# A change to a kernel

A Trainium2 kernel in Tile. Each change is traced through the code before it is run; then its result is given, and at the end why.

## The inputs

From the reference program:

~~~python
D_MODEL = 1024
BATCH = 1
SEQ = 512
DEPTH = 2
DEC_BATCH = 1
DEC_SEQ = 256
PAST_LEN = 128
HEAD_DIM = 64
A_WIDTH = D_MODEL // 2
A_HEADS = A_WIDTH // HEAD_DIM
B_WIDTH = D_MODEL - A_WIDTH
IN_AB = 3 * A_WIDTH + 3 * B_WIDTH
DILATED_BRANCHES = ((128, 1), (512, 4), (2048, 16))
CONV_WIDTH = 3
ROPE_THETA = 500000.0
ROPE_DIM = HEAD_DIM // 4
RWKV_HEAD = 64
RWKV_HEADS = D_MODEL // RWKV_HEAD
DECAY_LORA = 64
AAA_LORA = 64
GATE_LORA = 128
GN_EPS = 64e-5
N_MEM = 256
CA_HEADS = 4
CA_HEAD_DIM = D_MODEL // CA_HEADS
FF_RAW = -(-8 * D_MODEL // 3)
D_FF = -(-FF_RAW // 256) * 256
N_EVEN = (DEPTH + 1) // 2
N_ODD = DEPTH // 2
RMS_EPS = 1e-6
NEG_INF = -1e30
kernel_name = 'hybrid_dilated_conv_rwkv7_encoder'
~~~

The reference program's inputs, by name, type and shape:

~~~text
x_prompt: float32 [1, 512, 1024]
x_sample: float32 [1, 256, 1024]
mem_prompt: float32 [1, 256, 1024]
mem_sample: float32 [1, 256, 1024]
norm_mix: float32 [2, 1024]
norm_cross: float32 [2, 1024]
norm_mem: float32 [2, 1024]
norm_ffn: float32 [2, 1024]
norm_final: float32 [1024]
ab_w_in: float32 [1, 1024, 3072]
ab_w_out: float32 [1, 1024, 1024]
ab_conv: float32 [1, 3, 512]
rw_mu: float32 [1, 6, 1024]
rw_wr: float32 [1, 1024, 1024]
rw_wk: float32 [1, 1024, 1024]
rw_wv: float32 [1, 1024, 1024]
rw_wo: float32 [1, 1024, 1024]
rw_w0: float32 [1, 2, 1024]
rw_w1: float32 [1, 2, 1024, 64]
rw_w2: float32 [1, 2, 64, 1024]
rw_a0: float32 [1, 2, 1024]
rw_a1: float32 [1, 2, 1024, 64]
rw_a2: float32 [1, 2, 64, 1024]
rw_g1: float32 [1, 1024, 128]
rw_g2: float32 [1, 128, 1024]
rw_kk: float32 [1, 1024]
rw_ka: float32 [1, 1024]
rw_rk: float32 [1, 16, 64]
rw_lnx_w: float32 [1, 1024]
rw_lnx_b: float32 [1, 1024]
ca_wq: float32 [2, 1024, 1024]
ca_wkv: float32 [2, 1024, 2048]
ca_wo: float32 [2, 1024, 1024]
ffn_wgu: float32 [2, 1024, 5632]
ffn_wdown: float32 [2, 2816, 1024]
~~~

## The kernel

This version passes the check below. Parts that the changes do not touch are left out, as marked.

~~~python
import copy
import itertools
from contextlib import ExitStack, contextmanager
import concourse.bass as bass
import concourse.tile as tile
from concourse import mybir
from concourse.masks import make_identity
F32 = mybir.dt.float32
F32R = mybir.dt.float32r
I32 = mybir.dt.int32
AF = mybir.ActivationFunctionType
OP = mybir.AluOpType
AX = mybir.AxisListType
PSUM = bass.MemoryType.PSUM
D = 1024
KT = 8
SP, SS = 512, 256
T = SP + SS
SEQS = ((0, SP), (SP, T))
NMEM = 256
DFF = 2816
RMS_EPS = 1e-6
NBIG = 4
FILL = ([1.2, 1.2] + [1.05] * 3 + [1.] * 3, [.9] * 2 + [1.] * 3 + [.5, 0.])
PIECE = {256: 2, 512: 1, 768: 8}
EARLY = 8
LATE = ((8, 16), (16, 22))
LAST = ((0, 8), (8, 16), (16, 20), (20, 22))
class Net:
    def __init__(self, ctx, tc, a, xs=None):
        self.ctx, self.tc, self.nc, self.a = ctx, tc, tc.nc, a
        nc = self.nc
        pool = lambda name, bufs=1, **kw: ctx.enter_context(tc.tile_pool(name=name, bufs=bufs, **kw))
        self.cst = pool("cst")
        self.tp = pool("tp", 2)
        self.W, self.seqs = T, SEQS
        self.slots, self.wide = None, False
        self.open_x()
        self.nmm = 2
        self.open_dense()
    def big(self, name):
        pool, n = self.bigs
        tag, n = ("t", n) if self.slots else ("i", self.small) if name in ("xi", "kvr", "e", "tab") else ("t", n)
        return pool.tile([128, self.W], F32, name=name, tag=tag, bufs=n)
    def at(self, n):
        f = copy.copy(self)
        f.W, f.seqs = n, ((0, n),)
        return f
    def sm(self, *shape):
        n = 1
        for s in shape:
            n *= s
        t = self.psm.tile([128, 512], F32, name="sm" if self.psm is not self.pmm else "mm")[:, :n]
        return t if len(shape) == 1 else t.rearrange("p (a b) -> p a b", b=shape[-1])
    def open_x(self, side="right"):
        self.res = self.tc.tile_pool(name="res", bufs=1, side=side, reuse_waits="tile")
        pool = self.res.__enter__()
        self.xt = pool.tile([128, KT, T], F32, name="x")
        self.x = [self.xt[:, m, :] for m in range(KT)]
    def save_x(self, to, q):
        s0, s1 = SEQS[q]
        for m in range(KT):
            self.nc.sync.dma_start(to[q][m], self.x[m][:, s0:s1])
    def of(self, q):
        s0, s1 = SEQS[q]
        f = self.at(s1 - s0)
        f.x = [x[:, s0:s1] for x in self.x]
        return f
    def normed_of(self, q):
        s0, s1 = SEQS[q]
        xs, rstd = self.normed
        return [(h[:, s0:s1], l[:, s0:s1]) for h, l in xs], rstd[:, s0:s1]
    def close_x(self):
        self.res.__exit__(None, None, None)
        self.x = None
    def open_dense(self, small=3):
        self.dn = ExitStack()
        pool = lambda name, bufs=1, **kw: self.dn.enter_context(self.tc.tile_pool(name=name, bufs=bufs, reuse_waits="tile", **kw))
        self.wp = pool("wp", 2)
        self.xsp = pool("xsp")
        self.nrm = pool("nrm")
        self.bigs, self.small = (pool("bigs"), NBIG), small
        self.open_psum()
    def open_psum(self):
        self.pd = ExitStack()
        pool = lambda name, bufs: self.pd.enter_context(self.tc.tile_pool(name=name, bufs=bufs, space=PSUM, reuse_waits="tile"))
        self.pmm = pool("pmm", self.nmm)
        self.psm = pool("psm", 2)
    def close_dense(self):
        self.pd.close()
        self.dn.close()
    @contextmanager
    def phase(self, name="ph"):
        with self.tc.tile_pool(name=name, bufs=1, reuse_waits="tile") as p:
            old, self.ph = getattr(self, "ph", None), p
            yield p
            self.ph = old
    def consts(self):
        nc, a = self.nc, self.a
        self.ident = self.cst.tile([128, 128], F32, name="ident")
        make_identity(nc, self.ident)
        self.ones = self.cst.tile([128, 1], F32, name="ones")
        nc.vector.memset(self.ones, 1.0)
        self.mhalf = self.cst.tile([128, 16], F32, name="mhalf")
        nc.vector.memset(self.mhalf, -0.5)
        self.col = param_columns()
        n = sum(VECTORS.values())
        self.par = self.cst.tile([128, n], F32, name="par")
        nc.sync.dma_start(self.par, a["par"])
        self.mu = self.cst.tile([128, 2, 48], F32, name="mu")
        m = self.par[:, self.col["rw_mu"]:self.col["rw_mu"] + 48]
        nc.gpsimd.tensor_scalar(self.mu[:, 0], m, -1.0, 1.0, op0=OP.mult, op1=OP.add)
        nc.gpsimd.tensor_scalar(self.mu[:, 1], m, 0.5, None, op0=OP.mult)
    def p(self, name, i, m):
        c = self.col[name] + i * 8 + m
        return self.par[:, c:c + 1]
    def load_x(self, srcs):
        self.first = {}
        for h in range(0, KT, 2):
            if h in (2, 4):
                self.first[256 * (4 - h)] = next(self.wcols(self.a["ab_w_in"][0], 0, 8, 256 * (4 - h), 128))
            for src, (s0, s1) in zip(srcs, SEQS):
                self.nc.sync.dma_start(self.xt[:, h:h + 2, s0:s1], src[h * 128:(h + 2) * 128, :].rearrange("(k p) t -> p k t", p=128))
    def rsqrt(self, v, n, eps, scale):
        w = self.tp.tile([128, 16], F32, name="rs_w")
        self.nc.vector.tensor_scalar(w[:, :n], v, scale, eps, op0=OP.mult, op1=OP.add)
        return self.rsqrt_of(w, n)
    def rsqrt_of(self, w, n):
        y = self.tp.tile([128, 16], F32, name="rs_y")
        self.nc.gpsimd.tensor_tensor(y[:, :n], w[:, :n], self.mhalf[:, :n], op=OP.pow)
        return y
    def spread(self, y, n):
        nc = self.nc
        bc = self.big("bc").rearrange("p (t c) -> p t c", c=128)
        nc.vector.tensor_copy(bc[:, :n], y[:, :n].unsqueeze(2).to_broadcast([128, n, 128]))
        w = self.W if self.slots else max(self.W, SP)
        r = self.nrm.tile([128, w], F32, name="rstd" if w > SP else "rstd5", bufs=1)[:, :self.W]
        for t0 in range(0, n, 4):
            k = min(4, n - t0)
            ps = self.sm(k * 128)
            for t in range(k):
# ... lines 142 to 144 left out
    def square(self, m, x, acc=None, quick=False):
        nc = self.nc
        if m == 0:
            acc = self.nrm.tile([128, self.W], F32, name="acc", bufs=1)
            nc.scalar.activation(acc, x, AF.Square)
        else:
            sq = self.big("sq")
            nc.scalar.activation(sq, x, AF.Square)
            if quick and m == KT - 1:
                return acc, sq
            nc.gpsimd.tensor_add(acc, acc, sq)
        return acc
    def rstd(self, acc, spread=True):
        nc, n = self.nc, self.W // 128
        ps = self.sm(8)
        acc = acc if type(acc) is tuple else (acc,)
        for t in range(n):
            for i, s in enumerate(acc):
                nc.tensor.matmul(ps[:, t:t + 1], lhsT=s[:, t * 128:(t + 1) * 128], rhs=self.ones,
                                 start=i == 0, stop=i == len(acc) - 1)
        y = self.rsqrt(ps[:, :n], n, RMS_EPS, 1.0 / D)
        return self.spread(y, n) if spread else y
    def pair(self, tag="xs", bufs=16):
        if not self.slots:
            pool = self.xsp if tag == "xs" else self.ph
            return [pool.tile([128, self.W], F32R, name=tag, bufs=bufs) for _ in range(2)]
        if self.W > 256:
            return [self.slot(n)[:, :512].bitcast(F32R) for n in "ab"]
        t = self.slot("b").bitcast(F32R)
        return t[:, :256], t[:, 256:512]
    def slot(self, n):
        return self.slots.tile([128, 514], F32, name="f" + n, bufs=8)
    def split(self, src, g=None, tag="xs", bufs=16):
        nc = self.nc
        hi, lo = self.pair(tag, bufs)
        if g is None:
            nc.scalar.copy(hi, src)
            nc.vector.tensor_sub(lo, src, hi.bitcast(F32))
        else:
            nc.scalar.activation(hi, src, AF.Copy, scale=g)
            nc.vector.scalar_tensor_tensor(lo, src, g, hi.bitcast(F32), op0=OP.mult, op1=OP.subtract)
        return hi, lo
    def norm_in(self, name, l):
        out, ps = [], None
        for m in range(KT):
            out.append(self.split(self.x[m], self.p(name, l, m)))
            ps = self.square(m, self.x[m], ps)
        return out, ps
    def kept(self, key, nk):
        if key not in self.lows:
            self.lows[key] = self.lowd.tile([128, nk, 128], F32, name="low%d" % len(self.lows))
        return self.lows[key]
    def wcols(self, w, r0, nk, c0, n, keep=None):
        if self.slots:
            t = self.wtiles([([w[r0:r0 + nk * 128, j:j + 128]], nk) for j in range(c0, c0 + n, 128)])
            for j in range(c0, c0 + n, 128):
                yield t
            return
        nc = self.nc
        W = min(n, 2048 // nk // 128 * 128)
        cw = min(W, 1024 // nk // 128 * 128)
        for g0 in range(c0, c0 + n, W):
            g = min(W, c0 + n - g0)
            raw = self.wp.tile([128, nk, W], F32, name="wraw", bufs=2)
            nc.sync.dma_start(raw[:, :, :g], w[r0:r0 + nk * 128, g0:g0 + g].rearrange("(k p) c -> p k c", p=128))
            for j in range(0, g, cw):
                m = min(cw, g - j)
                hi = self.wp.tile([128, nk, cw], F32R, name="whi", bufs=2)
                lo = self.wp.tile([128, nk, cw], F32R, name="wlo", bufs=2)
                nc.scalar.copy(hi[:, :, :m], raw[:, :, j:j + m])
                nc.vector.tensor_sub(lo[:, :, :m], raw[:, :, j:j + m], hi[:, :, :m].bitcast(F32))
                for i in range(0, m, 128):
                    if keep:
                        nc.sync.dma_start(self.kept((*keep, (g0 + j + i) // 128), nk), lo[:, :, i:i + 128].bitcast(F32))
                    yield [(hi[:, k, i:i + 128], lo[:, k, i:i + 128]) for k in range(nk)]
    def wtiles(self, seq):
        nc = self.nc
        pool = self.slots or self.ph
        def load():
            for parts, nk, *scale in seq:
                for k0 in range(0, nk, 4):
                    n = min(4, nk - k0)
                    raw = (self.slot("a")[:, :512].rearrange("p (k c) -> p k c", c=128) if self.wide else
                           pool.tile([128, 4, 128], F32, name="traw", bufs=2))
                    c = 0
                    for w in parts:
                        e = c + w.shape[1]
                        nc.sync.dma_start(raw[:, :n, c:e], w[128 * k0:128 * (k0 + n), :].rearrange("(k p) c -> p k c", p=128))
                        c = e
                    lows = scale if scale and len(scale[0].shape) == 3 else ()
                    for f in () if lows else scale:
                        nc.vector.tensor_mul(raw[:, :n], raw[:, :n], f[:, k0:k0 + n].unsqueeze(2).to_broadcast([128, n, 128]))
                    hi = pool.tile([128, 4, 128], F32R, name="thi", bufs=3)
                    lo = pool.tile([128, 4, 128], F32R, name="tlo", bufs=3)
                    nc.scalar.copy(hi[:, :n], raw[:, :n])
                    if lows:
                        nc.sync.dma_start(lo[:, :n].bitcast(F32), lows[0][:, k0:k0 + n])
                    else:
                        (nc.gpsimd if self.slots else nc.vector).tensor_sub(lo[:, :n], raw[:, :n], hi[:, :n].bitcast(F32))
                    yield [(hi[:, k, :], lo[:, k, :]) for k in range(n)]
        it = load()
        cur = next(it, None)
        while cur:
            nxt = next(it, None)
            yield from cur
            cur = nxt
    def abreast(self, ws, xs):
        ps = [self.pmm.tile([128, self.W], F32, name="mm") for _ in ws]
        for k in range(KT):
            for t, w in zip(ps, ws):
                self.mm(t, w[k:k + 1], xs[k:k + 1], k == 0, k == KT - 1)
        return ps
    def mm(self, ps, w, xs, start=True, stop=True):
        for _ in self.mms(ps, w, xs, start, stop):
            pass
    def products(self, ps, pairs):
        for k, (a, b) in enumerate(pairs):
            for j, (u, v) in enumerate(((0, 0), (0, 1), (1, 0))):
                self.nc.tensor.matmul(ps, lhsT=a[u], rhs=b[v], start=k == 0 and j == 0, stop=k == len(pairs) - 1 and j == 2)
    def mms(self, ps, w, xs, start=True, stop=True):
        nc = self.nc
        n = len(xs) if type(xs) is list else KT
        for k in range(n):
            xh, xl = xs[k] if type(xs) is list else next(xs)
            wh, wl = w[k] if type(w) is list else next(w)
            for s0, s1 in self.seqs:
                nc.tensor.matmul(ps[:, s0:s1], lhsT=wh, rhs=xh[:, s0:s1], start=start and k == 0, stop=False)
                nc.tensor.matmul(ps[:, s0:s1], lhsT=wh, rhs=xl[:, s0:s1], start=False, stop=False)
                nc.tensor.matmul(ps[:, s0:s1], lhsT=wl, rhs=xh[:, s0:s1], start=False, stop=stop and k == n - 1)
            if (k + 1) % PIECE[self.W] == 0 and k + 1 < n:
                yield
    def ffn(self, l, given=None, groups=((0, 8), (8, 16), (16, 22)), keep=None, outs=None):
        nc = self.nc
        gu, dn = self.a["ffn_wgu"][l], self.a["ffn_wdown"][l]
        c = 128 * groups[0][0]
        low = ("gu",) if given else None
        pre = ahead(self.wcols(gu, 0, 8, c, 256, low), self.wcols(gu, 0, 8, DFF + c, 256, low))
        first = None
        if given:
            xs, rstd = given
        else:
            xs, acc = self.norm_in("norm_ffn", l)
            first = self.abreast([next(w) for w in pre], xs)
            rstd = self.rstd(acc)
            self.normed = xs, rstd
        for h0, h1 in groups:
            hid = []
            for j in range(h0, h1, 2):
                if j != groups[0][0]:
                    pre = [self.wcols(gu, 0, 8, j * 128, 256, low), self.wcols(gu, 0, 8, DFF + j * 128, 256, low)]
                wg, wu = pre
                for i in range(2):
                    pg, pu = first or (None, None)
                    if not first:
                        pg = self.pmm.tile([128, self.W], F32, name="mm")
                        self.mm(pg, next(wg), xs)
                    g = self.big("g")
                    nc.vector.tensor_mul(g, pg, rstd)
                    th = self.big("th")
                    nc.scalar.activation(th, g, AF.Tanh, scale=0.5)
                    if not first:
                        pu = self.pmm.tile([128, self.W], F32, name="mm")
                        self.mm(pu, next(wu), xs)
                    first = None
                    u = self.big("u")
                    nc.vector.scalar_tensor_tensor(u, pu, 0.5, rstd, op0=OP.mult, op1=OP.mult)
                    nc.vector.tensor_mul(u, u, g)
                    nc.vector.scalar_tensor_tensor(u, th, 1.0, u, op0=OP.add, op1=OP.mult)
                    if keep is None:
                        hid.append(self.split(u, tag="hid"))
                    else:
                        hid.append(self.at(SP).split(u[:, :SP], tag="hid"))
                        f = self.at(SS)
                        f.ph = self.hs
                        keep.append(f.split(u[:, SP:], tag="hs", bufs=2 * (h1 - h0)))
            if h1 == DFF // 128 and outs:
                self.ffn_end(l, hid, outs)
            else:
                (self if keep is None else self.of(0)).ffn_down(l, h0, hid, low and ("dn", h0))
    def ffn_down(self, l, h0, hid, low=None):
        n = len(hid)
        for m, w in enumerate(self.wcols(self.a["ffn_wdown"][l], h0 * 128, n, 0, D, low)):
            ps = self.pmm.tile([128, self.W], F32, name="mm")
            self.mm(ps, w, hid)
            self.nc.vector.tensor_add(self.x[m], self.x[m], ps)
    def ffn_small(self, l, x, hid, part, h):
# ... lines 331 to 333 left out
        xs, acc = self.norm_in("norm_ffn", l)
# ... lines 335 to 338 left out
        NH = DFF // 128
        ws = []
        for h0 in range(h, NH, 4):
            h1 = min(h0 + 4, NH)
            ws += [([gu[:, c:c + 128]], 8, self.lows["gu", c // 128]) for j in range(h0, h1) for c in (j * 128, DFF + j * 128)]
            g0 = max(g for g, _ in LATE if g <= h0)
            ws += [([dn[h0 * 128:h1 * 128, c:c + 128]], h1 - h0, self.lows["dn", g0, c // 128][:, h0 - g0:h1 - g0])
                   for c in range(0, D, 128)]
        ws = self.wtiles(ws)
        for h0 in range(h, NH, 4):
            h1 = min(h0 + 4, NH)
            for j in range(h0, h1):
                ps = self.pmm.tile([128, self.W], F32, name="mm")
# ... lines 352 to 359 left out
                ps = self.pmm.tile([128, self.W], F32, name="mm")
# ... lines 361 to 367 left out
            for m in range(KT):
                ps = self.pmm.tile([128, self.W], F32, name="mm")
# ... lines 370 to 389 left out
    def mem_kv(self, l):
# ... lines 391 to 393 left out
        for m in range(KT):
            t = self.slots.tile([128, 512], F32, name="traw", bufs=2) if self.slots else self.big("mst")
# ... lines 396 to 399 left out
        for m, w in enumerate(self.wcols(a["ca_wkv"][l], 0, 8, 0, 2 * D)):
            ps = self.pmm.tile([128, self.W], F32, name="mm")
# ... lines 402 to 412 left out
    def ca(self, l, kv):
        nc, a = self.nc, self.a
        KV = {}
        def load(h):
            for m in (2 * h, 2 * h + 1):
                for i, n in ((m, "K"), (KT + m, "V")):
                    t = self.at(512).big("kvr")
                    nc.sync.dma_start(t, self.kvd[l][i])
                    hl = [kv.tile([128, 512], F32R, name=n + s, bufs=2 if n == "K" else 3) for s in "hl"]
                    nc.scalar.copy(hl[0], t)
                    nc.gpsimd.tensor_sub(hl[1], t, hl[0].bitcast(F32))
                    KV[n, m] = hl
        wq, = ahead(self.wcols(a["ca_wq"][l], 0, 8, 0, D))
        xs, acc = self.norm_in("norm_cross", l)
        load(0)
        def query(h, st):
            st["q"] = []
            first = self.abreast([next(wq), next(wq)], xs) if h == 0 else None
            for i in range(2):
                if first:
                    ps = first[i]
                else:
                    ps = self.pmm.tile([128, T], F32, name="mm")
                    self.mm(ps, next(wq), xs)
                st["q"].append(self.split(ps, tag="q", bufs=6))
                yield
        def attend(h, st):
            q = st["q"]
            pT = [self.ph.tile([128, 2, T], F32R, name="pT" + s, bufs=1) for s in "hl"]
            def turn(p, t2):
                p2 = self.psm.tile([128, 2, 2, 128], F32, name="sm")
                for i in range(2):
                    for f in range(2):
                        nc.tensor.transpose(p2[:, f, i, :], p[:, i, f * 128:(f + 1) * 128], self.ident)
                hi, lo = cut(pT, slice(None), slice(t2 * 256, t2 * 256 + 256))
                p2 = p2.rearrange("p f i t -> p f (i t)")
                nc.scalar.copy(hi, p2)
                nc.vector.tensor_sub(lo, p2, hi.bitcast(F32))
            todo = None
            for t2 in range(3):
                s = t2 // 2
                ps = self.psm.tile([128, 2, NMEM], F32, name="sm")
# ... lines 455 to 458 left out
                mx = self.tp.tile([128, 2], F32, name="mx")
# ... lines 460 to 462 left out
                den = self.tp.tile([128, 2], F32, name="den")
# ... lines 464 to 476 left out
            for c in range(2):
                ps = self.pmm.tile([128, T], F32, name="mm")
                for s, (s0, s1) in enumerate(SEQS):
                    v = KV["V", 2 * h + c]
                    self.products(ps[:, s0:s1], [(cut(v, slice((2 * s + f) * 128, (2 * s + f + 1) * 128)),
                                                  cut(pT, f, slice(s0, s1))) for f in range(2)])
                st["o"].append(self.split(ps, tag="o", bufs=4))
                yield
        def out(h, st):
            for m, w in enumerate(self.wcols(a["ca_wo"][l], h * 256, 2, 0, D)):
                ps = self.pmm.tile([128, T], F32, name="mm")
                self.mm(ps, w, st["o"])
                nc.vector.tensor_add(self.x[m], self.x[m], ps)
                if m % 2:
                    yield
        st = [{} for _ in range(4)]
        weave((query(0, st[0]), 2))
        r16 = self.tp.tile([128, 8], F32, name="r16")
# ... lines 495 to 501 left out
    def mixer0_tables(self, pool):
        nc, a = self.nc, self.a
        BF, NS = mybir.dt.bfloat16, 896
        self.cnt = pool.tile([128, NS], BF, name="cnt")
        self.mask = pool.tile([128, NS], BF, name="mask")
        H = NS // 4
# ... lines 508 to 526 left out
    def mixer0(self):
        nc, a = self.nc, self.a
        w_in, w_out = a["ab_w_in"][0], a["ab_w_out"][0]
        shuf = list(range(8, 16)) + list(range(8)) + list(range(16, 32))
        xs = [self.split(x, self.p("norm_mix", 0, m)) for m, x in enumerate(self.x)]
        ps = None
        for m in range(KT):
            ps = self.square(m, self.x[m], ps, True)
        self.rot = [self.m0c.tile([128, SP], F32, name=f"rot{i}") for i in range(2)]
        for i in range(2):
            nc.sync.dma_start(self.rot[i], a["rot"][i])
        def product(col, tag="mm", **kw):
            ps = self.pmm.tile([128, T], F32, name=tag, **kw)
            self.mm(ps, next(self.wcols(w_in, 0, 8, col, 128)), xs)
            return ps
        def proj(col, scale=1.0):
            ps = early.pop(col, None) or product(col)
            z = self.big("z")
            nc.vector.scalar_tensor_tensor(z, ps, scale, rstd, op0=OP.mult, op1=OP.mult)
            return z
# ... lines 547 to 549 left out
        def rotary(z):
            r = self.big("r")
            nc.vector.stream_shuffle(r, z, shuf)
            for s0, s1 in SEQS:
                nc.vector.tensor_mul(r[:, s0:s1], r[:, s0:s1], self.rot[1][:, :s1 - s0])
                nc.gpsimd.tensor_mul(z[:, s0:s1], z[:, s0:s1], self.rot[0][:, :s1 - s0])
            nc.vector.tensor_add(z, z, r)
            return z
        def half(z, to, rest):
            for t, r, rows in zip(to, rest, heads):
                nc.scalar.copy(t[rows], z[rows])
                nc.gpsimd.tensor_sub(r[rows], z[rows], t[rows].bitcast(F32))
        def other(t, h, src):
            nc.sync.dma_start(t[heads[1 - h]].bitcast(F32), src)
        heads = [slice(0, 64), slice(64, 128)]
        def keys(p, o):
            z = rotary(proj(512 + p * 128))
            hi = [self.ph.tile([128, T], F32R, name="qk", bufs=12) for _ in heads]
            lo = [self.ph.tile([128, T], F32R, name="qk", bufs=12) for _ in heads]
            half(z, hi, lo)
            for h, rows in enumerate(heads):
                for t in (hi[h], lo[h]):
                    other(t, h, t[rows].bitcast(F32))
            o["k"] = list(zip(hi, lo))
            yield
            z = rotary(proj(p * 128, 0.125))
            o["q"] = [self.ph.tile([128, T], F32R, name="qk", bufs=12) for _ in heads]
# ... lines 577 to 580 left out
        def values(p, o):
            o["v"] = proj(1024 + p * 128)
            yield
        def turned(o):
            v = o["v"]
            V = o["V"] = [self.ph.tile([128, 6, 128], F32R, name="V" + s, bufs=1) for s in "hl"]
            for h in range(2):
                ps = self.psm.tile([128, 3, 128], F32, name="sm")
                for i in range(3):
                    nc.tensor.transpose(ps[:, i, :], v[:, (3 * h + i) * 128:(3 * h + i + 1) * 128], self.ident)
                hi, lo = cut(V, slice(3 * h, 3 * h + 3))
                nc.scalar.copy(hi, ps)
                nc.vector.tensor_sub(lo, ps, hi.bitcast(F32))
        def attend(p, o):
            q, k = o["q"], o["k"]
            py = self.pmm.tile([128, T], F32, name="py", bufs=1)
            def turn(e, pT, hs, s0, t, n):
                p2 = self.psm.tile([128, 4, 128], F32, name="sm")
                for i in range(n // 128):
                    nc.tensor.transpose(p2[:, i, :], e[:, i * 128:(i + 1) * 128], self.ident)
                hi, lo = cut(pT, slice(0, n // 128), slice(t % 2 * 128, t % 2 * 128 + 128))
                nc.scalar.copy(hi, p2[:, :n // 128])
                nc.vector.tensor_sub(lo, p2[:, :n // 128], hi.bitcast(F32))
                if t % 2:
                    c = s0 + t * 128 - 128
                    vs = slice(0, hs.stop)
                    self.products(py[vs, c:c + 256], [(cut(o["V"], s0 // 128 + i, vs), cut(pT, i)) for i in range(n // 128)])
            todo = None
            for h in (1, 0):
                hs = slice(64 * h, 64 * h + 64)
                for s0, s1 in SEQS:
                    n = s1 - s0
                    for t in range(n // 128):
                        if t % 2 == 0:
                            pT = [self.ph.tile([128, 4, 256], F32R, name="pT" + s, bufs=1) for s in "hl"]
                        off = 384 - 128 * t
                        ps = self.psm.tile([128, 512], F32, name="sm")
# ... lines 618 to 621 left out
                        mx = self.tp.tile([128, 1], F32, name="mx0")
                        nc.vector.tensor_tensor_reduce(e[:, :n], ps[:, :n], self.mask[:, off:off + n], -1.0, 3e38,
                                                       OP.add, OP.min, mx)
                        nc.scalar.activation(e[:, :n], e[:, :n], AF.Exp, bias=mx, scale=-1.0)
                        den = self.tp.tile([128, 1], F32, name="den0")
# ... lines 627 to 637 left out
        def conv(p, o):
# ... lines 639 to 643 left out
            yb = proj(1536 + p * 128)
            nc.vector.tensor_scalar_mul(h, u, self.cw(1, p))
            for s0, s1 in SEQS:
                for j, x, y in ((0, 0, 1), (2, 1, 0)):
                    to = h[:, s0 + y:s1 - x]
                    nc.vector.scalar_tensor_tensor(to, u[:, s0 + x:s1 - y], self.cw(j, p), to, op0=OP.mult, op1=OP.add)
            nc.vector.tensor_mul(h, h, yb)
            o["yb"] = self.split(h, tag="y", bufs=6)
            yield
        def out(p, o):
            wa = self.wcols(w_out, p * 128, 1, 0, D)
            wb = self.wcols(w_out, 512 + p * 128, 1, 0, D)
            for m in range(KT):
                ps = self.pmm.tile([128, T], F32, name="mm")
                self.mm(ps, next(wa), [o["ya"]], stop=False)
                self.mm(ps, next(wb), [o["yb"]], start=False)
                nc.vector.tensor_add(self.x[m], self.x[m], ps)
                if m % 2:
                    yield
        st = [{} for _ in range(4)]
        part = lambda f, p: f(p, st[p])
        two = lambda f, p: lump(part(f, p), .5)
        mem_norm, mem = self.at(512).mem_norm(), lump(self.at(512).mem_kv(0), 6)
# ... lines 667 to 672 left out
        def attends():
            for p in range(4):
                turned(st[p])
                yield from attend(p, st[p])
        weave((attends(), 52), (itertools.chain(*dense), 70), (mem_norm, 32, 12))
        weave((part(out, 3), 4))
    def cw(self, j, p):
        c = self.col["ab_conv"] + 4 * j + p
        return self.par[:, c:c + 1]
    def mixer1_tables(self, c):
        nc = self.nc
        self.tri = c.tile([128, 2, 128], F32, name="tri2")
        with self.tc.tile_pool(name="tri", bufs=1) as t:
            v = t.tile([128, 128], F32, name="cmp")
            nc.gpsimd.iota(v, pattern=[[1, 128]], base=0, channel_multiplier=-1, allow_small_or_imprecise_dtypes=True)
            tri = t.tile([128, 2, 128], F32, name="tri")
# ... lines 689 to 698 left out
        self.gmu = c.tile([128, 2, 48], F32, name="gmu")
# ... lines 700 to 702 left out
        self.blk = c.tile([128, 128], F32, name="blk")
# ... lines 704 to 706 left out
        self.id32 = c.tile([128, 32], F32, name="id32")
        for q in range(4):
            nc.vector.tensor_copy(self.id32[32 * q:32 * q + 32, :], self.ident[32 * q:32 * q + 32, 32 * q:32 * q + 32])
        self.lane = c.tile([128, 2], F32, name="lanes")
        nc.vector.tensor_reduce(self.lane[:, 0:1], self.id32[:, 0:16], axis=AX.X, op=OP.add)
        nc.vector.tensor_reduce(self.lane[:, 1:2], self.id32[:, 16:32], axis=AX.X, op=OP.add)
        self.head0 = c.tile([128, 8, 64], mybir.dt.bfloat16, name="head0")
        nc.vector.memset(self.head0, 1.0)
        nc.vector.memset(self.head0[:, :, 0:1], 0.0)
        k0 = self.col["rw_ka"]
        self.ka = c.tile([128, 2, 8], F32, name="ka2")
        nc.vector.tensor_scalar(self.ka[:, 0, :], self.par[:, k0:k0 + 8], 0.5, None, op0=OP.mult)
        nc.vector.tensor_scalar(self.ka[:, 1, :], self.par[:, k0:k0 + 8], -0.5, 1.0, op0=OP.mult, op1=OP.add)
        self.half = c.tile([128, 4, 8], F32, name="half")
# ... lines 721 to 724 left out
    def rwkv_in(self, x, save, L):
# ... lines 726 to 734 left out
        def shift(m):
            s = x[m]
            if self.slots:
                z = self.slot("a")
                z, x[m] = z[:, :n + 2], z[:, n + 2:2 * n + 2]
            else:
                z = self.ph.tile([128, n + 2], F32, name=f"xn{m}")
            xn[m] = z
            nc.gpsimd.memset(z[:, 0:1], 0.0)
            nc.gpsimd.memset(z[:, n + 1:n + 2], 0.0)
            nc.vector.scalar_tensor_tensor(z[:, 1:n + 1], s, self.p("norm_mix", 1, m), rstd, op0=OP.mult, op1=OP.mult)
            nc.gpsimd.tensor_add(x[m], z[:, 0:n], z[:, 2:n + 2])
        def mixed(i, tag="xs", bufs=16):
            for m in range(KT):
                if not xn[m]:
                    shift(m)
                t = self.big("xi")
                nc.scalar.activation(t, xn[m][:, 1:n + 1], AF.Copy, scale=self.mu[:, 0, 8 * i + m:8 * i + m + 1])
                nc.vector.scalar_tensor_tensor(t, x[m], self.mu[:, 1, 8 * i + m:8 * i + m + 1], t, op0=OP.mult, op1=OP.add)
                yield self.split(t, tag=tag, bufs=bufs)
# ... lines 755 to 763 left out
        def low(i):
            ps = self.pmm.tile([128, n], F32, name="mm")
            yield from self.mms(ps, lora, mixed(i, "xl", 8))
            t = self.big("pt")
            self.low_end(i, t, ps)
            nc.sync.dma_start(L["wag".index(LOW[i])], t)
            yield
        def full(c, i):
            wcs = self.wcols(a["rw_w" + c][0], 0, 8, 0, D, (c,))
            ps = [(self.pmm.tile([128, n], F32, name="mm"), wc) for wc in itertools.islice(wcs, 3)]
# ... lines 774 to 780 left out
            for m in range(KT):
                if m < len(ps):
                    t = ps[m][0]
                else:
                    t = self.pmm.tile([128, n], F32, name="mm")
# ... lines 786 to 793 left out
        for _ in take(fulls[0], KT + 3):
            pass
        for _ in take(lows, p):
# ... lines 797 to 800 left out
    def low_end(self, i, to, ps):
        nc = self.nc
        if LOW[i] == "a":
            nc.scalar.copy(to, ps)
        else:
            nc.scalar.activation(to, ps, AF.Tanh, scale=0.5 if LOW[i] == "g" else 1.0)
        if LOW[i] == "g":
            nc.vector.tensor_scalar(to, to, 0.5, 0.5, op0=OP.mult, op1=OP.add)
    def small_low(self, x, L, mix, rstd, nxt):
        nc, n = self.nc, PIECE[self.W]
        xs, sq = [], None
# ... lines 812 to 819 left out
        for j, i in enumerate(LOW):
# ... lines 821 to 824 left out
            ps = [self.pmm.tile([128, self.W], F32, name="mm") for _ in range(2)]
# ... lines 826 to 846 left out
    def small_in(self, mixed, nxt, save):
        nc, a, n = self.nc, self.a, PIECE[self.W]
        for j, (c, i) in enumerate(FULL):
# ... lines 850 to 855 left out
            def out(m, ps):
                z = self.big("pt")
                nc.scalar.copy(z, ps)
                nc.sync.dma_start(save[c, m], z)
            for m in cols:
                ps = self.pmm.tile([128, self.W], F32, name="mm")
# ... lines 862 to 864 left out
            pss = [self.pmm.tile([128, self.W], F32, name="mm") for _ in last]
# ... lines 866 to 877 left out
    def rwkv_out(self, z, x):
# ... lines 879 to 885 left out
        for m, w in enumerate(self.wcols(self.a["rw_wo"][0], 0, 8, 0, D)):
            ps = self.pmm.tile([128, self.W], F32, name="mm")
# ... lines 888 to 893 left out
    def rwkv_out_part(self, k0, zs, x):
        for m, w in enumerate(self.wcols(self.a["rw_wo"][0], 128 * k0, len(zs), 0, D)):
            ps = self.pmm.tile([128, self.W], F32, name="mm")
            for _ in self.mms(ps, w, zs):
                pass
            self.nc.vector.tensor_add(x[m], x[m], ps)
    def head_rsqrt(self, sq, eps, scale, clamp, big, pool):
        nc = self.nc
        ps = pool.tile([128, 4, 2], F32, name="e")
# ... lines 903 to 905 left out
        w = self.tp.tile([128, 16], F32, name="rs_w")
# ... lines 907 to 914 left out
        out = pool.tile([128, 512], F32, name="e")
# ... lines 916 to 918 left out
    def mixer1_scan(self, L, rkv, zs, bvs, fill):
        nc, a, ph = self.nc, self.a, self.ph
        KAPPA = 0.6065306597126334
        W, NC_ = 512, 8
# ... lines 923 to 927 left out
        NG = 4
        t6 = lambda name: ph.tile([128, 8 * 65], F32, name=name, tag="t", bufs=6)[:, :W]
        tt = lambda name: self.tl.tile([128, W], F32, name=name, tag="tt", bufs=3)
# ... lines 931 to 935 left out
        X_ = [ph.tile([128, 16, 64], F32, name=f"Xinv{i}") for i in range(2)]
        XL = ph.tile([128, 16, 32], F32, name="XL0")
        for X in X_:
            nc.vector.memset(X, 0.0)
        eye = ph.tile([128, 2, 16, 16], F32, name="eye")
# ... lines 941 to 943 left out
        S_ = [ph.tile([128, 2, 128], F32, name=f"S{i}") for i in range(4)]
        for S in S_:
            nc.vector.memset(S, 0.0)
        def wide(lhsT, rhs, pool):
            ps = pool.tile([128, W], F32, name="e")
            for (c, l), r in zip(lhsT, rhs):
                nc.tensor.matmul(ps[:, c], lhsT=l, rhs=r, start=True, stop=True)
            return ps
        def prep(u, o):
# ... lines 953 to 956 left out
            for n in ("k", "r", "v"):
                io[n] = ph.tile([128, W], F32, name="io" + n, bufs=1)
# ... lines 959 to 961 left out
            w2 = ph.tile([128, 2, 256], F32, name="w2r", bufs=1)
# ... lines 963 to 971 left out
            AR = []
            BK = []
            dec = ph.tile([128, 2 * NC_], F32, name="dec", bufs=3)
            o.update(AR=AR, BK=BK, dec=dec)
            ks = None
            def second(i, d):
                rows = lohi[d]
                th = t6("th")
                ps = wide([(c, w2[rows, i, 128 * j:128 * j + 128]) for j, (p, c) in enumerate(parts)],
                          [Lq[i][rows]] * np_, self.pp)
                for p, c in parts:
                    to = th[:, rc(c)][:, ::-1] if d else th[:, c]
                    nc.scalar.activation(to, ps[:, c], AF.Tanh, scale=0.5, bias=self.half[:, 2 * i + d, p:p + 1])
                return th
            for d in range(2):
# ... lines 987 to 992 left out
                E = ph.tile([128, NC_ * 65], F32, name="E", tag="t", bufs=6).rearrange("p (c t) -> p c t", c=NC_)
# ... lines 994 to 1003 left out
                bk = ph.tile([128, NC_, 2, 64], F32, name=f"bk{d}", bufs=3 - d)
                ar = ph.tile([128, NC_, 2, 64], F32, name=f"ar{d}", bufs=3 - d)
# ... lines 1006 to 1028 left out
            for p, c in parts:
                rk = ph.tile([128, 128], F32, name="rk", bufs=2)
# ... lines 1031 to 1036 left out
        def inverse(u, o):
            o["G"] = []
            AR, BK = o["AR"], o["BK"]
            o["X"] = X_[u % 2]
            st = steps[units[u][0]]
            for i in range(NG):
                gt = ph.tile([128, 2, 2, 2, 128], F32, name="G", bufs=7)
                ps = [self.pg.tile([128, 2, 2, 128], F32, name=f"g{h}") for h in range(2)]
# ... lines 1045 to 1062 left out
            xt = ph.tile([128, 16, 32], F32, name="lane", bufs=1)
            nc.vector.transpose(xt.rearrange("p m (a s) -> p m a s", a=2), XL.rearrange("p u (a m) -> p m a u", a=2))
            xr = ph.tile([128, 16, 16], F32, name="xr", bufs=1)
            nc.vector.scalar_tensor_tensor(xr, xt[:, :, 0:16], self.lane[:, 0:1], xt[:, :, 16:32], op0=OP.mult, op1=OP.add)
            yield
            t16 = ph.tile([128, 64], F32, name="lt2", bufs=1)
# ... lines 1069 to 1079 left out
            X1 = o["X1"] = ph.tile([128, 16, 32], F32, name="X1", bufs=1)
            nc.vector.transpose(X1, XL)
            yield
            G, Y = o["G"], ph.tile([128, 16, 32], F32, name="Y", bufs=1)
# ... lines 1084 to 1086 left out
            ps = self.pg.tile([128, 16, 32], F32, name="g1")
# ... lines 1088 to 1092 left out
            ps = self.pg.tile([128, 16, 32], F32, name="g0")
# ... lines 1094 to 1100 left out
        def merge(u, o):
            X1, G, Y = o["X1"], o["G"], o["Y"]
            X = o["X"]
# ... lines 1104 to 1108 left out
            ps = self.pg.tile([128, 16, 32], F32, name="g1")
# ... lines 1110 to 1118 left out
            ps = self.pg.tile([128, 16, 32], F32, name="g0")
# ... lines 1120 to 1127 left out
        def scan(u, o):
# ... lines 1129 to 1131 left out
            v2 = ph.tile([128, NC_, 2, 64], F32, name="v2", bufs=1)
# ... lines 1133 to 1139 left out
            def pour():
                todo[0] += rate[2 + u] / 24
                while todo[0] >= 1:
                    todo[0] -= 1
                    with tc.issue_after(last[0].ins):
                        next(fill, None)
            def mm(o, lhsT, rhs, start=False):
                last[0] = nc.tensor.matmul(o, lhsT=lhsT, rhs=rhs, start=start, stop=False, skip_group_check=True)
            def ahead(i):
                g = st[2 * i:2 * i + 2]
                uv = ph.tile([128, 2, 2, 128], F32, name="uv", bufs=2)
                ps = self.pe.tile([128, 2, 128], F32, name="e")
# ... lines 1152 to 1155 left out
                bt = ph.tile([128, 2, 2, 128], F32, name="BT", bufs=2)
                ps = self.pe.tile([128, 2, 2, 128], F32, name="e")
# ... lines 1158 to 1163 left out
            ybank = self.py.tile([128, W], F32, name="y")
# ... lines 1165 to 1167 left out
            for i in range(NG):
                uv, bt = nxt
                for j in range(2):
# ... lines 1171 to 1173 left out
                    C = self.pc.tile([128, 384], F32, name="C")
                    P, U, Z = C[:, 0:128], C[:, 128:256], C[:, 256:384].rearrange("p (d v) -> p d v", d=2)
# ... lines 1176 to 1182 left out
                    R = ph.tile([128, 128], F32, name="R", bufs=2)
# ... lines 1184 to 1210 left out
                    if after:
                        state[ch] = S1
                        if after > 1:
                            left[ch] = ph.tile([128, 2, 64], F32, name="Sd", bufs=2)
# ... lines 1215 to 1223 left out
        def tail(u, o):
# ... lines 1225 to 1228 left out
            g2 = self.tl.tile([128, 256], F32, name="g2", bufs=1)[:, :128 * len(parts)]
# ... lines 1230 to 1248 left out
        NU = len(units)
# ... lines 1250 to 1257 left out
        for _ in fill:
            pass
        z = []
        for n in "krv":
            t = ph.tile([128, W], F32, name="io" + n, bufs=1)
# ... lines 1263 to 1266 left out
    def fill_len(self):
        n, m = -(-8 // PIECE[256]), -(-8 // PIECE[512])
        h = DFF // 128 - EARLY
        return (6 + 27 * n + 2 * h * n + 8 * sum(-(-min(4, h - i) // PIECE[256]) for i in range(0, h, 4)),
                4 + 16 * m + 1 + 8 * m)
# ... lines 1272 to 1285 left out
        yield from f.rwkv_out([zs[0][m] for m in range(KT)], xsave[0])
    def mixer1(self, l=1):
        tc, nc = self.tc, self.nc
        with tc.tile_pool(name="spill", bufs=1, space=bass.MemoryType.DRAM) as dram:
            dt = lambda n, w: dram.tile([128, w], F32, name=n)
# ... lines 1291 to 1310 left out
            with tc.tile_pool(name="lora", bufs=1, side="right") as lora, \
                    tc.tile_pool(name="fill", bufs=1, side="right", reuse_waits="tile") as f.slots:
# ... lines 1313 to 1315 left out
                with tc.tile_pool(name="tail", bufs=1, side="right", reuse_waits="tile") as self.tl, self.phase(), ExitStack() as c:
                    L = [[lora.tile([128, s1 - s0], F32, name=f"l{q}{n}") for n in "wag"] for q, (s0, s1) in enumerate(SEQS)]
                    for d, t in zip(Ld, L[0]):
                        nc.sync.dma_start(t, d)
                    pool = lambda name, bufs: c.enter_context(tc.tile_pool(name=name, bufs=bufs, space=PSUM, reuse_waits="tile"))
# ... lines 1321 to 1333 left out
    def ffn_end(self, l, hid, outs):
        nc = self.nc
        ws = list(self.wcols(self.a["ffn_wdown"][l], DFF - 128 * len(hid), len(hid), 0, D))
        for q, (s0, s1) in enumerate(SEQS):
# ... lines 1338 to 1340 left out
            for m in range(KT):
                ps = f.pmm.tile([128, f.W], F32, name="mm")
# ... lines 1343 to 1350 left out
def cut(p, *i):
    return [t[(slice(None), *i)] for t in p]
def ahead(*gens):
    return [itertools.chain([next(g)], g) for g in gens]
def lump(g, n):
    while True:
        for _ in range(max(1, int(n))):
            if next(g, True) is not None:
                return
        for _ in range(max(1, int(1 / n))):
            yield
def take(g, n):
    for _ in range(n):
        if next(g, True) is not None:
            return
        yield
def weave(*parts):
    parts = [[s[0] if s else 0, n, g] for g, n, *s in parts]
    while parts:
        q = min(parts, key=lambda q: q[0] / q[1])
        q[0] += 1
        if next(q[2], True) is not None:
            parts.remove(q)
def go(n, xs, ys):
    dram = n.ctx.enter_context(n.tc.tile_pool(name="kvd", bufs=1, space=bass.MemoryType.DRAM))
    n.memn = [dram.tile([128, 512], F32, name=f"memn{m}") for m in range(KT)]
    n.kvd = [[dram.tile([128, 512], F32, name=f"kvd{l}{m}") for m in range(2 * KT)] for l in range(2)]
    n.xpart = [dram.tile([128, SS], F32, name=f"xpart{m}") for m in range(KT)]
    n.xsave = [[dram.tile([128, s1 - s0], F32, name=f"xsave{q}{m}") for m in range(KT)] for q, (s0, s1) in enumerate(SEQS)]
# ... lines 1380 to 1382 left out
    def cross(l):
        with n.tc.tile_pool(name="kv", bufs=1) as kvp:
            with n.phase():
                n.ca(l, kvp)
    with n.tc.tile_pool(name="m0c", bufs=1) as n.m0c, n.phase():
# ... lines 1388 to 1392 left out
    n.hsp = n.tc.tile_pool(name="hs", bufs=1, reuse_waits="tile")
# ... lines 1394 to 1404 left out
def shape_constants():
    import numpy as np
    inv = (np.float32(500000.0) ** (np.float32(-2.0) * np.arange(8, dtype=np.float32) / np.float32(16))).astype(np.float32)
    ang = inv[:, None] * np.arange(SP, dtype=np.float32)[None, :]
    rot = np.zeros((2, 128, SP), np.float32)
    rot[0] = 1.0
    for h in (0, 64):
        rot[0, h:h + 8] = rot[0, h + 8:h + 16] = np.cos(ang)
        rot[1, h:h + 8] = -np.sin(ang)
        rot[1, h + 8:h + 16] = np.sin(ang)
    return {"rot": rot}
LOW = {5: "g", 1: "w", 4: "a"}
FULL = (("v", 3), ("k", 2), ("r", 0))
VECTORS = dict(norm_mix=16, norm_cross=16, norm_mem=16, norm_ffn=16, norm_final=8, rw_mu=48, rw_w0=16, rw_a0=16,
               rw_kk=8, rw_ka=8, rw_rk=8, rw_lnx_w=8, rw_lnx_b=8, ab_conv=12)
def param_columns():
    out, n = {}, 0
    for k, r in VECTORS.items():
        out[k] = n
        n += r
    return out
def lay_out(inputs):
    import numpy as np
    v = {k: np.asarray(x) for k, x in inputs.items()}
    out = {k: x for k, x in v.items() if k not in VECTORS and k[:2] not in ("x_", "me")}
    out["mem"] = np.concatenate([v[k][0].T for k in ("mem_prompt", "mem_sample")], axis=1)
    out.update({k: x[0].T for k, x in v.items() if k[:2] == "x_"})
    out["par"] = np.concatenate([v[k].reshape(-1, 128) for k in VECTORS], axis=0).T
    out.update(shape_constants())
    return {k: np.ascontiguousarray(x) for k, x in out.items()}
def kernel(**inputs):
# ... lines 1436 to 1440 left out
    for name, v in lay_out(inputs).items():
        arrays[f"in_{name}_dram"] = v
        a[name] = nc.dram_tensor(f"in_{name}_dram", v.shape, mybir.dt.from_np(v.dtype), kind="ExternalInput").ap()
    ys = [nc.dram_tensor(f"out_{i}_dram", (D, n), F32, kind="ExternalOutput").ap() for i, n in enumerate((SP, SS))]
# ... lines 1445 to 1449 left out
~~~

## The check

Each version is built for the chip and then run in the instruction-level simulator with its race detector on. The run must end, and the outputs must be finite and agree with the reference within bounds. A version can fail by a data race, a semaphore race, a deadlock, NaN or inf, wrong values, a read of memory that it has not written, or a refusal by the build. The simulator fills memory that was never written with NaN and refuses most reads of bytes that still belong to an earlier tile. Tile gives a tile its slot at its first write; tiles of one tag take their slots in the order in which the code first writes them, while other ready work may be reordered; a deadlock over slots is found when the kernel is built. The race detector takes semaphore waits and drains, with what follows from them, as order. Queue order serves between TensorE's matmuls and transposes, except in the row-tile case below; on another engine it does not order a compute instruction's write after an earlier compute instruction's read, whatever the distance. It also counts as data races, when nothing orders them, two engines on one PSUM bank and 32-partition quadrant, reads included; two matmuls from different row tiles of one tiling mode into one bank and quadrant; and two Pool instructions in which different Q7 cores both read or both write the same 16 partitions, the cores being counted from each operand's start partition. A wait on an engine's compute instruction covers its earlier compute instructions. Most reads of SBUF or PSUM bytes last written under another tensor's name are refused, padding included.

## Change 1, to the kernel above

~~~diff
--- before.py
+++ after.py
@@ -202,21 +202,27 @@
             return
         nc = self.nc
         W = min(n, 2048 // nk // 128 * 128)
-        cw = min(W, 1024 // nk // 128 * 128)
+        cw = min(W, 1024 // max(2, nk) // 128 * 128)
         for g0 in range(c0, c0 + n, W):
             g = min(W, c0 + n - g0)
             raw = self.wp.tile([128, nk, W], F32, name="wraw", bufs=2)
             nc.sync.dma_start(raw[:, :, :g], w[r0:r0 + nk * 128, g0:g0 + g].rearrange("(k p) c -> p k c", p=128))
             for j in range(0, g, cw):
                 m = min(cw, g - j)
-                hi = self.wp.tile([128, nk, cw], F32R, name="whi", bufs=2)
-                lo = self.wp.tile([128, nk, cw], F32R, name="wlo", bufs=2)
-                nc.scalar.copy(hi[:, :, :m], raw[:, :, j:j + m])
-                nc.vector.tensor_sub(lo[:, :, :m], raw[:, :, j:j + m], hi[:, :, :m].bitcast(F32))
+                parts = []
+                for k0 in range(0, nk, -(-nk // 2)):
+                    k1 = min(nk, k0 - (-nk // 2))
+                    hi = self.wp.tile([128, k1 - k0, cw], F32R, name="whi", bufs=4)
+                    lo = self.wp.tile([128, k1 - k0, cw], F32R, name="wlo", bufs=4)
+                    nc.scalar.copy(hi[:, :, :m], raw[:, k0:k1, j:j + m])
+                    nc.vector.tensor_sub(lo[:, :, :m], raw[:, k0:k1, j:j + m], hi[:, :, :m].bitcast(F32))
+                    parts.append((k0, k1, hi, lo))
                 for i in range(0, m, 128):
                     if keep:
-                        nc.sync.dma_start(self.kept((*keep, (g0 + j + i) // 128), nk), lo[:, :, i:i + 128].bitcast(F32))
-                    yield [(hi[:, k, i:i + 128], lo[:, k, i:i + 128]) for k in range(nk)]
+                        low = self.kept((*keep, (g0 + j + i) // 128), nk)
+                        for k0, k1, _, lo in parts:
+                            nc.sync.dma_start(low[:, k0:k1], lo[:, :, i:i + 128].bitcast(F32))
+                    yield [(hi[:, k, i:i + 128], lo[:, k, i:i + 128]) for k0, k1, hi, lo in parts for k in range(k1 - k0)]
     def wtiles(self, seq):
         nc = self.nc
         pool = self.slots or self.ph
@@ -535,9 +541,20 @@
         self.rot = [self.m0c.tile([128, SP], F32, name=f"rot{i}") for i in range(2)]
         for i in range(2):
             nc.sync.dma_start(self.rot[i], a["rot"][i])
+        head = lambda p: [2048 + 128 * p, 2560 + 128 * p, 1536 + 128 * p]
+        keyq = lambda p: [512 + 128 * p, 128 * p]
+        cols = [1024, *head(0), *keyq(1), 1152, *head(1), *keyq(2), *head(2), 1280, *keyq(3), *head(3), 1408]
+        made = {}
+        def make():
+            if cols:
+                c = cols.pop(0)
+                made[c] = next(self.wcols(w_in, 0, 8, c, 128))
+        make()
         def product(col, tag="mm", **kw):
             ps = self.pmm.tile([128, T], F32, name=tag, **kw)
-            self.mm(ps, next(self.wcols(w_in, 0, 8, col, 128)), xs)
+            w = made.pop(col)
+            make()
+            self.mm(ps, w, xs)
             return ps
         def proj(col, scale=1.0):
             ps = early.pop(col, None) or product(col)
~~~

### Trace

1. The diff, in order.
 - `cw` now divides by `max(2, nk)`. Only nk = 1 changes, from 1024 to 512 columns.
 - `whi`/`wlo` in pool `wp`: each chunk becomes one or two tiles along k, `bufs` 2 to 4. The copy, the subtraction and `parts` follow.
 - `keep`: one DRAM write per part into `low[:, k0:k1]`.
 - The yielded list is gathered over the parts.
 - `mixer0`: `cols`, `made`, `make()`. `product` pops a ready weight and prepares the next one before its matmuls.

2. Do the parts cover k exactly? The step is `-(-nk // 2)`, and `k1 = min(nk, k0 - (-nk // 2))`.
 - nk = 8: step 4, parts (0,4) and (4,8).
 - nk = 6: `-6 // 2` is -3, parts (0,3) and (3,6).
 - nk = 4: (0,2) and (2,4).
 - nk = 2: (0,1) and (1,2).
 - nk = 1: `-1 // 2` is -1, one part (0,1).
 - An odd nk = 3 gives (0,2) and (2,3).

 The list `for k0, k1, hi, lo in parts for k in range(k1 - k0)` holds nk pairs in rising k. Each names its own part with a local index, so `mms` and `abreast` (`w[k:k+1]`) see the same order and values.

3. Is every read column written? With nk = 8 and n = 128, W = 128, cw = 128 and m = 128. With nk = 1 and D = 1024, j = 0 and 512 with m = 512. Both operations write `[:, :, :m]` and the yields take `i` below m. The operands remain SBUF F32R outputs of ScalarE and VectorE with partition start 0, so they are legal. Closed.

4. Space. The largest parts are nk = 8: 4 × 128 = 512 elements; nk = 4: 2 × 256 = 512; nk = 2: 1 × 512; nk = 1: 512; nk = 6: 384. That is 2048 B × 4 = 8192 B per tag. Before it was 4096 B × 2 = 8192 B. No growth.

5. The kept lows. `self.kept(..., nk)` returns `[128, nk, 128]` in DRAM. The parts write k 0..3 and 4..7 for nk = 8, or 0..2 and 3..5 for nk = 6. `wtiles` reads `lows[0][:, k0:k0 + n]`. For a group of six from g0 = 16, a read of 0..3 spans both writes. These are accesses to one tile, so each write becomes a dependency of the read. The list comprehension's names stay local to it. The `for k0, k1, _, lo in parts` loop rebinds outer names that are reassigned before their next use. Closed.

6. Several chunks live at once: can four slots hold what two held? A chunk with nk ≥ 2 takes two quarter-size slots where it took one half-size slot.
 - `ffn_end` takes `list(self.wcols(...))`, and its last group in `LAST` is (20, 22), so nk = 2 and W = 1024. There are two chunks of 512 columns, formerly 2 of 2 slots and now 4 of 4. It fits exactly.
 - `abreast([next(w) for w in pre], xs)` in `ffn` needs two chunks, four tiles. It fits.
 - `abreast([next(wq), next(wq)], xs)` in `ca` is the same.
 - `full` takes three through `islice(wcs, 3)`: six tiles for four slots, formerly three for two. The third chunk waits for the first. The first one's matmuls do not need the third's weights, and the 16 `xs` slots hold all eight pairs. Releasing part 0 after k = 3 only frees space earlier. The rest of `full` is left out.

7. `load_x` prepares columns 512 (h = 2) and 0 (h = 4), four tiles per tag, so all slots are taken. Then `make()` for 1024 is traced before those weights are used. Does it block them? Its raw tile takes a freed `wraw` slot. Its `whi` copy waits until a part of column 512 or 0 is released. The consumers of `self.first` lie in the left-out lines around `early`. They need `xs` and older weights, not the 1024 weights, and ready work may be reordered ahead of the waiting copy. No cycle shows.

8. `product` in steady state. `w = made.pop(col)` holds two slots and `make()` asks for two more, then the matmuls read `w`. At the first trip (1024) the tiles of 2048 are the next request. At a middle trip (1152) they are those of `head(1)[0]` = 2176. At the last (1408) `cols` is empty and nothing is made. Even if the new tiles must wait, the matmuls on `w` do not depend on them and release two slots. The PSUM tile `ps` is first written by those matmuls, not by `make`.

9. The prepared weight now stays live across `out(p)`. `out` opens `wa` and `wb` with nk = 1. Before, each held a 1024-column tile, both slots through m = 7. Now made = 2, wa = 1, wb = 1: four of four. At m = 4 `next(wa)` asks for columns 512..1023, and its older tile had its last reader at m = 3. That reader needs only `wa`, `wb` and its `ps`. `wb` goes likewise. So `out` advances.

10. Could another weight user enter between two yields of `out` and close a cycle through the `mm` tag? Such a chunk would need two slots while `wa`, `wb` and the prepared weight hold four, and its `ps` would precede the next `ps` of `out`. In the earlier code `wa` and `wb` held both slots over the same span, so a chunk opened there would have met the same cycle, and the build of that version ended. A chunk begun before `out` by `mem_kv` finishes on its own weights and already has its `ps`. The left-out dense order is therefore bounded to orders without a new chunk inside `out`.

11. `mem_kv` beside the prepared weight: chunk X takes two and made takes two. With request order c1, X, c2, X', c2 follows the release of c1 and X' follows X. Neither c1's nor X's matmuls need the later ones. With two `mm` slots, one `ps` each is enough. Closed for the printed loop.

12. Does `made.pop(col)` meet its key each time? Only one key is present, so the order must match exactly. `keys` asks 512 + 128p then 128p, which is `keyq`. `values` asks 1024 + 128p. `conv` ends with `proj(1536 + p * 128)`, the last of `head`; its first two products are left out. The count is 1 + 3 + 2 + 1 + 3 + 2 + 3 + 1 + 2 + 3 + 1 = 22. With 512 and 0 taken from `self.first` that is 24 = 4 × 6, and no column is missing or doubled. The dense order across p is left out, so it remains the unconfirmed point; no printed line contradicts it.

13. Hazards. All new tiles come from `wp` with tracked accesses. A slot's next writer waits for the TensorE readers and, where kept, for the DMA read of `lo`. PSUM tiles, their banks and the accumulation flags are unchanged. By the Trainium skill's PSUM page, the first matmul of a group clears the bits; `start and k == 0` still marks that one, since k runs over the joined list.

14. Weighing. No race, value change or space growth follows from the printed lines. The riskiest new access is the prepared weight held through `out(p)` under four `whi` slots. It is closed by `cw` = 512 for nk = 1, which leaves `wa` and `wb` one slot each. The remaining doubt is the fixed order in `cols` against unseen lines. The forecast is a pass.

Verdict before the run: it passes the check (chance of passing: 83 in 100).

### Result

The version deadlocked.

~~~text
DeadlockException: Deadlock detected!
Tile wraw_3802 (needed by I-3803, InstDMACopy from kernel.py::209) is waiting for a slot of tag 'wraw' (without tag= or offset=, a tile's tag is its name) of pool 'wp' (bufs=2); all of that tag's slots are held by wraw_3748, wraw_3790.
Tile mm_3829 (needed by I-3830, InstMatmult from kernel.py::277) is waiting for a slot of tag 'mm' (without tag= or offset=, a tile's tag is its name) of pool 'pmm' (bufs=2); all of that tag's slots are held by mm_3789, mm_3815.
If the tiles on a line above must be live at the same time, raise bufs= for their tag or give some of them another tag.
  line 1462, in kernel: with tile.TileContext(nc, schedule_with_timeline_sim=True) as tc, ExitStack() as ctx:
~~~

## Trying a fix

The numbering fits `out(p, o)` in `mixer0`: `mm_3789` is m = 0; `wraw_3790` is the raw tile of `wa`; five split instructions or tiles and six matmuls lead to `wraw_3802`, that of `wb`; `mm_3815` and `mm_3829` are m = 1 and 2. With `cw` = 512 under W = 1024, `wa`'s raw tile is read again at m = 4, so it outlives its first split. `wraw_3748` is likely `mem_kv`'s, between its two 128-column chunks. Thus `wb` gets no raw slot, both `mm` tiles stay unfinished, and m = 4 is never reached. The changed `cw` line set this off. A repair must free each raw tile after one split; narrowing W to 512 for nk = 1 does so without enlarging `whi` and `wlo`.

~~~diff
--- before.py
+++ after.py
@@ -202,5 +202,5 @@
             return
         nc = self.nc
-        W = min(n, 2048 // nk // 128 * 128)
+        W = min(n, 2048 // nk // 128 * 128 if nk > 1 else 512)
         cw = min(W, 1024 // max(2, nk) // 128 * 128)
         for g0 in range(c0, c0 + n, W):
~~~

For nk = 1, W and `cw` are now both 512, so `wa`'s raw tile is free after its one split, and `wb` can take it while the other slot stays held. At m = 4 each generator takes a raw slot again, briefly. No tag grows. The remaining risk is a `whi` or `wlo` cycle in the left-out dense order, with the prepared weight, `wa` and `wb` holding all four slots; the earlier version's two-slot use makes that unlikely. Chance of passing: 80 in 100.

The patched version passed the check.

The run confirms that narrowing W for nk = 1 cures the deadlock for the check; the patched version was not run on a chip. That `wraw_3748` is `mem_kv`'s remains a guess at left-out lines. "A repair must free each raw tile after one split" is too wide: with nk = 8, W = 256 and `cw` = 128 still take two. Given up is the single 1024-column load that `wa` and `wb` each had.

## Why change 1 failed

The deciding rule is given with the check: tiles of one tag are first written in the order in which the code writes them, so the second split of `wa`'s raw tile, which needs no PSUM bank, cannot take its `whi` slot before the first split of `wb`, which is itself waiting for a raw slot. The wait for `mm` follows from this stall and is not what closes the cycle. Before the change `cw` equalled W for nk = 1: one copy and one subtraction read the whole raw tile, and it was free before the first matmuls.

On a chip. The build stops while the instructions are being ordered, so no program exists and nothing reaches a chip.

The trace in hindsight. Step 9 went wrong. It says "four of four" and "So `out` advances" after counting only `whi` slots. It never asked who still reads `raw[:, k0:k1, j:j + m]` once `cw` is below W. Step 3 had even written "j = 0 and 512", which shows a raw tile staying live between two `next` calls, yet tested only whether columns were written.

Step 10 compared the new code with the old through `wa` and `wb` holding both `whi` slots, and so passed over the span of `wraw`, which did change. Step 11 considered `mem_kv` beside the prepared weight, but not a half-read raw tile beside `wa`'s. Two `wraw` slots against one half-read tile each for `wa` and `wb` already left none to spare for a third user. Step 14 then named `cw` = 512 as the line that closes the risk. It does leave `wa` and `wb` one `whi` slot each, but it is also the line that opens the deadlock over `wraw`; the patched version keeps it safe by making W as narrow.

Step 12's doubt about the order in `cols` is settled by the passing run: each `made.pop(col)` met its key.

To carry over. When a generator's inner chunk becomes narrower than the tile it loads, recount the slots of the source tile as well as those of the outputs: it stays live until the split of its last chunk has read it, across every yield of a woven consumer.
